# A change to a kernel

A Trainium2 kernel in raw Bass. Each change is traced through the code before it is run; then its result is given, and at the end why.

## The inputs

From the reference program:

~~~python
D_MODEL = 2048
BATCH = 1
SEQ = 256
DEPTH = 1
EPS = 1e-6
D_MIX = D_MODEL
RET_HEADS = 8
RET_DV = D_MIX // (2 * RET_HEADS)
RET_DK = RET_DV // 2
RET_CHUNK = 128
RET_W = RET_HEADS * RET_DV
NSA_HEADS = 8
NSA_GROUPS = 2
NSA_HPG = NSA_HEADS // NSA_GROUPS
NSA_DH = D_MIX // (2 * NSA_HEADS)
NSA_W = NSA_HEADS * NSA_DH
KV_W = NSA_GROUPS * NSA_DH
CMP_LEN = 32
CMP_STRIDE = 16
CMP_HIDDEN = 2 * NSA_DH
SEL_BLOCK = 64
SEL_TOPK = 16
SEL_QCHUNK = 32
WINDOW = 512
WIN_QBLOCK = 128
N_BUCKETS = 32
MAX_DISTANCE = 128
PEER_HEADS = 8
PEER_NKEYS = 128
PEER_N = PEER_NKEYS * PEER_NKEYS
PEER_DQ = 256
PEER_TOPK = 16
PEER_TOKCHUNK = 128
SPLITS = (RET_HEADS * RET_DK, RET_HEADS * RET_DK, RET_W, RET_W, NSA_W, 6 * KV_W, 3 * NSA_HEADS)
IN_COLS = 2 * RET_HEADS * RET_DK + 2 * RET_W + NSA_W + 6 * KV_W + 3 * NSA_HEADS
kernel_name = 'hybrid_retnet_nsa_peer'
_drawn_inputs = setup_inputs
def setup_inputs(seed: int = 0) -> dict:
    key = jax.random.key(seed)
    ks = jax.random.split(key, 16)
    nrm = jax.random.normal
    f32 = jnp.float32
    return {
        'x': nrm(ks[0], (BATCH, SEQ, D_MODEL), f32),
        'norm1_g': 1.0 + 0.02 * nrm(ks[1], (DEPTH, D_MODEL), f32),
        'w_in': nrm(ks[2], (DEPTH, D_MODEL, IN_COLS), f32) * D_MODEL ** -0.5,
        'rel_bias': 0.5 * nrm(ks[3], (N_BUCKETS, NSA_HEADS), f32),
        'ret_gn_g': 1.0 + 0.02 * nrm(ks[4], (DEPTH, RET_W), f32),
        'cmp_pe': 0.2 * nrm(ks[5], (DEPTH, 2, CMP_LEN, NSA_DH), f32),
        'cmp_w1': nrm(ks[6], (DEPTH, 2, CMP_LEN * NSA_DH, CMP_HIDDEN), f32) * (CMP_LEN * NSA_DH) ** -0.5,
        'cmp_w2': nrm(ks[7], (DEPTH, 2, CMP_HIDDEN, NSA_DH), f32) * CMP_HIDDEN ** -0.5,
        'nsa_out_g': 1.0 + 0.02 * nrm(ks[8], (DEPTH, NSA_W), f32),
        'w_out': nrm(ks[9], (DEPTH, D_MIX, D_MODEL), f32) * D_MIX ** -0.5,
        'norm2_g': 1.0 + 0.02 * nrm(ks[10], (DEPTH, D_MODEL), f32),
        'peer_wq': nrm(ks[11], (DEPTH, D_MODEL, PEER_HEADS * PEER_DQ), f32) * D_MODEL ** -0.5,
        'peer_subkeys': nrm(ks[12], (DEPTH, 2, PEER_NKEYS, PEER_DQ // 2), f32) * (PEER_DQ // 2) ** -0.5,
        'peer_u': nrm(ks[13], (DEPTH, PEER_N, D_MODEL), f32) * D_MODEL ** -0.5,
        'peer_v': 0.5 * nrm(ks[14], (DEPTH, PEER_N, D_MODEL), f32),
        'norm_f_g': 1.0 + 0.02 * nrm(ks[15], (D_MODEL,), f32),
    }
def setup_inputs(seed=0):
    import zlib
    import numpy as np
    out = dict(_drawn_inputs(seed))
    spreads = {}
    factors = {}
    for name, (base, spread) in spreads.items():
        noise = np.random.default_rng([zlib.crc32(name.encode()), seed]).standard_normal(out[name].shape)
        drawn = base * np.exp(spread * noise) if base else spread * noise
        out[name] = __import__('jax').numpy.asarray(drawn.astype(out[name].dtype))
    for name, factor in factors.items():
        out[name] = (out[name] * factor).astype(out[name].dtype)
    return out
~~~

## The kernel

This version passes the check below. Parts that the changes do not touch are left out, as marked.

~~~python
import math
from contextlib import ExitStack
import concourse.bass as bass
import numpy as np
from concourse import mybir
F32 = mybir.dt.float32
F32R = mybir.dt.float32r
U32 = mybir.dt.uint32
ALU = mybir.AluOpType
ACT = mybir.ActivationFunctionType
AX = mybir.AxisListType
P = 128
T = 256
D = 2048
KT = D // P
EPS = 1e-6
RET_HEADS, RET_DK = 8, 64
NSA_HEADS, GROUPS, DH = 8, 2, 128
HPG = NSA_HEADS // GROUPS
CMP_LEN, CMP_STRIDE = 32, 16
NCMP = (T - CMP_LEN) // CMP_STRIDE + 1
CPAD = 16
N_BUCKETS, MAX_DISTANCE = 32, 128
NEG = -1e30
PH, PK, NKEYS = 8, 16, 128
GROUP_J = 8
# ... lines 27 to 29 left out
RAW = 4
PAIRS = 8
M_OUT1, M_OUT2, M_WQ, M_PEER = 44, 52, 60, 76
HALF = NKEYS // 2
def m_u(half): return M_PEER + 2 * HALF * half
def m_v(half): return m_u(half) + HALF
def raw_at(m): return m + 8 if not isinstance(m, int) or m >= PAIRS + 8 else m if m < PAIRS else PAIRS + 2 * (m - PAIRS)
def v_halves(half): return 2 * HALF * half
TD = 192
TS = T - TD
SLOTS = PH * PK
PAIR_TILES = SLOTS * TS // P
GROUP = 4
ROUTED = 32
GATE_BLOCKS, BATCHES = HALF - ROUTED, TD // 8
GATED_EARLY = ROUTED
# ... lines 46 to 49 left out
def pair_items():
    rows = [("u", GROUP * q + x) for q in range(2) for x in range(GROUP)]
# ... lines 52 to 55 left out
ITEMS = pair_items()
# ... lines 57 to 82 left out
    out = np.zeros((N_BUCKETS + 1, len(dist)), np.float32)
    out[np.where(dist >= 0, buckets(dist), N_BUCKETS), np.arange(len(dist))] = 1.0
    return out
# ... lines 86 to 92 stand in the diff
    swap = np.zeros((P, P), np.float32)
    half = RET_DK // 2
    for m in range(P):
# ... lines 96 to 117 left out
def build(nc, a, out):
    with ExitStack() as ctx:
        def sb(name, shape, dt=F32):
            return ctx.enter_context(nc.sbuf_tensor(name, shape, dt))
        def sem(name):
            return ctx.enter_context(nc.semaphore(name))
        bank = [ctx.enter_context(nc.psum_tensor(f"bank{b}", [P, 512], F32)) for b in range(8)]
        def at(name, words, shape, dt=F32):
            return nc.alloc_sbuf_tensor_at(name, shape, dt, offset=SBUF_0 + 4 * words)
# ... lines 127 to 133 stand in the diff
        onehots_sb = at("onehots_sb", 20480, [P, 4096])
        res_back = at("res_back", 20480, [P, 4096])
# ... lines 136 to 142 stand in the diff
        choiceT = at("choiceT", 50432, [P, 3, T])
        base = at("base", 51200, [P, 3 * P + 3 * TS])
        subk = at("subk", 51776, [P, 2, NKEYS])
        gains = at("gains", 52032, [P, 2 * KT + 16])
        gate = at("gate", 52080, [P, 2, 3 * NSA_HEADS])
        small = at("small", 52128, [P, 72])
        rstd = at("rstd", 52200, [P, T])
        pairs = at("pairs", 52456, [P, 2, PAIR_TILES])
# ... lines 151 to 157 stand in the diff
        eps, rb = small[:, 32:33], small[:, 40:48]
        proj = arena[:, 0:W_IN_TILES * T]
        def tile(f, n=1): return proj[:, f * T:(f + n) * T]
        rv_tok = arena[:, 11264:13312].rearrange("p (t n) -> p t n", t=2)
        v_tok = arena[:, 13312:14336].rearrange("p (t n) -> p t n", t=2)
# ... lines 163 to 193 left out
        def ysq(c):
            at = (4096, 4608, 13312, 13824)[c]
            return arena[:, at:at + 512]
        xn = hT[:, :].rearrange("p (k t) -> p k t", k=KT)
# ... lines 198 to 206 left out
        cab = arena[:, 14336:14848].rearrange("p (s n) -> p s n", s=2)
        cab_u = arena[:, 14336:14848].bitcast(U32).rearrange("p (s n) -> p s n", s=2)
        choice = arena[:, 14848:15616].rearrange("p (s t n) -> p s t n", s=3, t=2)
        picked = arena[:, 15616:15872].rearrange("p (x n) -> p x n", x=2)
# ... lines 211 to 224 stand in the diff
        x_loaded = [sem(f"x_loaded{x}") for x in range(4)]
        bias_in_loaded, gains_loaded, base_loaded, wg_loaded, mid_loaded, decay_loaded, xres_loaded = (
            sem(s) for s in ("bias_in_loaded", "gains_loaded", "base_loaded", "wg_loaded", "mid_loaded", "decay_loaded", "xres_loaded"))
        consts_ready, act_hi_ready, act_lo_ready, sq_ready, ss_ready, log_ready, rstd_ready, xn_ready, sq_summed, sq_step, unscaled = (
            sem(s) for s in ("consts_ready", "act_hi_ready", "act_lo_ready", "sq_ready", "ss_ready", "log_ready", "rstd_ready", "xn_ready",
                             "sq_summed", "sq_step", "unscaled"))
        rows_ready, rows_copied, rows_stored, bias_loaded, cbias_ready, cbias_copied = (
            sem(s) for s in ("rows_ready", "rows_copied", "rows_stored", "bias_loaded", "cbias_ready", "cbias_copied"))
        wg_hi_ready, wg_lo_ready, gate_acc, gate_scaled, gate_turned, gate_exp, gate_step, gate_ready = (
            sem(s) for s in ("wg_hi_ready", "wg_lo_ready", "gate_acc", "gate_scaled", "gate_turned", "gate_exp", "gate_step", "gate_ready"))
        blk_ready, gelu_ready, hid_turned, hid_ready, kc_acc, kc_copied, zeroed, wide_ready, vc_acc, vch_ready, v_turned, v_copied = (
            sem(s) for s in ("blk_ready", "gelu_ready", "hid_turned", "hid_ready", "kc_acc", "kc_copied", "zeroed", "wide_ready", "vc_acc", "vch_ready",
# ... lines 237 to 239 left out
        s_acc, s_biased, s_max, s_nmax, p_exp, p_rec, p_coef, p_ready, pT_acc, pT_copied, pv_done, o_copied = (
            sem(s) for s in ("s_acc", "s_biased", "s_max", "s_nmax", "p_exp", "p_rec", "p_coef", "p_ready", "pT_acc",
                             "pT_copied", "pv_done", "o_copied"))
        swapped, rot_sin, rot_cos, rotated, rv_turned, rv_copied = (
            sem(s) for s in ("swapped", "rot_sin", "rot_cos", "rotated", "rv_turned", "rv_copied"))
        osq_ready, oss_acc, olog, orstd, mixed = (sem(s) for s in ("osq_ready", "oss_acc", "olog", "orstd", "mixed"))
        r_acc, r_decayed, y_acc, y_copied, yc_acc, yc_copied, ysq_ready, yss_acc, ylog, yrstd, silu_ready, ynorm = (
            sem(s) for s in ("r_acc", "r_decayed", "y_acc", "y_copied", "yc_acc", "yc_copied", "ysq_ready", "yss_acc", "ylog",
                             "yrstd", "silu_ready", "ynorm"))
        res_stored, q_scores, q_copied, route, route_exp, choices_ready, ch_turned, ch_copied = (
            sem(s) for s in ("res_stored", "q_scores", "q_copied", "route", "route_exp", "choices_ready", "ch_turned", "ch_copied"))
# ... lines 251 to 267 stand in the diff
        units = 2 * NSA_HEADS
        UNIT0, ROT, TURN_V, RET0 = 20, 36, 38, 41
        u_rows, v_rows = a["u_rows"], a["v"].rearrange("i j d -> (i j) d")
        block = ctx.enter_context(nc.Block())
        @block.sync
        def _(sp):
            def load(src, n):
                sp.dma_start(raw[:, n % RAW, :], src).then_inc(raw_loaded[n % RAW], 16)
# ... lines 276 to 313 left out
            for s in range(RAW):
                if s == 2:
                    sp.wait_ge(act_lo_ready, KT + 4)
# ... lines 317 to 321 left out
            with sp.Fori(0, KT // RAW) as lap:
                for s in range(RAW):
                    load_after(a["wq"][RAW * lap + s], RAW * lap + (M_WQ - RAW + s), s)
            def load_after_block(src, done, s):
# ... lines 326 to 337 stand in the diff
                    for s in range(RAW):
                        load_after_block(a["u"][RAW * lap + (HALF * half + s)], RAW * lap + (m_u(half) - RAW + s + 1), s)
                def load_v(mv, s):
# ... lines 341 to 347 stand in the diff
                first = 0 if half == 0 else HALF // GROUP_J - GATED_EARLY // GROUP_J
                for q in range(early):
                    for r in range(GROUP_J):
                        load_v(GROUP_J * q + r, r % RAW)
                        if half == 0 and q == 0 and r == 3:
                            sp.wait_ge(gate_rows, BATCHES)
                            sp.wait_ge(res_stored, 16)
                            sp.dma_start(res_back[:, :], res_dram).then_inc(res_loaded, 16)
                    if q == 1:
                        for s in range(2):
                            sp.wait_ge(gate_stored[s], 16 * (TD // 32))
                        for g in range(2):
                            load_gates(g, g)
                for q in range(early, HALF // GROUP_J):
                    x = first + q - early
                    if x >= 2:
                        sp.wait_ge(gated, GROUP_J * (x - 1))
# ... lines 365 to 381 stand in the diff
            pool.dma_start(rows_dram, head_rows.unsqueeze(1).to_broadcast([NSA_HEADS, P, BIAS_W])).then_inc(rows_stored, 16)
            pool.wait_ge(rows_stored, 16)
            pool.wait_ge(block_done, PAIRS)
            for part in range(2):
                first = P * (1 - part)
                skew = bass.AP(tensor=rows_dram.tensor, offset=P - 1 + first,
                               ap=[[BIAS_W - 1, P], [P * BIAS_W, NSA_HEADS], [1, P * (part + 1)]])
                pool.dma_start(bias[:, :, P * part:P * part + P * (part + 1)], skew).then_inc(bias_loaded, 16)
            pool.wait_ge(acc_evacuated, M_WQ)
# ... lines 391 to 396 left out
            def fetch(i):
                kind, j = ITEMS[i]
# ... lines 399 to 404 left out
            def store_gates(x):
                pool.wait_ge(gate_evac, 2 * x + 2)
                t0 = 16 * x
# ... lines 408 to 410 left out
            for b in range(PAIRS_LISTED, 4 * HALF):
                r = b - ROUTED
                if b == ROUTED:
                    pool.wait_ge(ch_copied, 3)
                if b == HALF + 8:
# ... lines 416 to 424 stand in the diff
                for i in ahead:
                    fetch(i)
        @block.tensor
        def _(pe):
            mm = nc.tensor.matmul
# ... lines 430 to 459 left out
            rows = N_BUCKETS + 1
# ... lines 461 to 490 left out
            for j in range(8):
                kind, q, slot = j // 4, j % 4, 2 * (j % 2) + 1
                weights_block(PAIRS + j, j)
                pe.wait_ge(raw_loaded[slot], 16 * (PAIRS // RAW + 1 + j // 2))
                for l in range(8):
                    at = (CMP_LEN * kind + 8 * q + l) * 30
# ... lines 497 to 521 left out
            for tt in range(2):
                for h in range(NSA_HEADS):
                    at, g = (tt * 8 + h) * CPAD, h // HPG
# ... lines 525 to 547 left out
            def weigh(u):
                h, branch = u // 2, u % 2
                g, dst = h // HPG, bank[6 + h % 2]
                at = branch * T + g * DH
# ... lines 552 to 559 left out
            def r_scores(h):
                part = slice(RET_DK * (h % 2), RET_DK * (h % 2 + 1))
# ... lines 562 to 655 left out
            with pe.Fori(1, KT // RAW) as lap:
                for s in range(RAW):
                    weights_block(RAW * lap + (M_WQ + s), s)
# ... lines 659 to 674 stand in the diff
                    for x in range(8):
                        tt, g0 = 1 - x // 4, 4 * (x % 4)
# ... lines 677 to 710 left out
            def gate_batch(b):
# ... lines 712 to 715 left out
                for t in range(8):
                    last = mm(bank[4 + 2 * (b % 2) + t // 4][:, (t % 4) * P:(t % 4 + 1) * P],
                              onehot[:, b % 2, 0, t, :], onehot[:, b % 2, 1, t, :], start=True, stop=True)
                last.then_inc(gate_rows, 1)
            for r in range(GATE_BLOCKS):
# ... lines 721 to 726 stand in the diff
                        u_block(r, r, 1, opening=(r == 0))
# ... lines 728 to 775 stand in the diff
                        for j in range(4):
# ... lines 777 to 796 stand in the diff
            def round_block(m, s, raw_slot, laps):
                ac.wait_ge(raw_loaded[raw_slot], 16 * laps)
                if not (isinstance(m, int) and m < 2):
                    ac.wait_ge(block_done, m - 1)
                do(hi[:, s % 2, :], raw[:, raw_slot, :], ACT.Copy).then_inc(hi_ready, 1)
# ... lines 802 to 804 left out
            def round_lap(m, lap, s, base_lap):
                ac.wait_ge(raw_loaded[s], 16 * lap + 16 * base_lap)
                ac.wait_ge(block_done, m - 1)
                do(hi[:, s % 2, :], raw[:, s, :], ACT.Copy).then_inc(hi_ready, 1)
            def rsqrt(src, dst, width, logged, ready, count):
                do(dst, src, ACT.Ln, bias=eps, scale=1.0 / width).then_inc(logged, 1)
                ac.wait_ge(logged, count)
                do(dst, dst, ACT.Exp, scale=-0.5).then_inc(ready, 1)
# ... lines 813 to 862 left out
            def exps(u):
# ... lines 864 to 866 left out
                do(pw[:, u % 2, P:3 * P], pw[:, u % 2, P:3 * P], ACT.Exp, bias=st[:, 3:4],
                   accum_out=st[:, 5:6]).then_inc(p_exp, 1)
# ... lines 869 to 942 left out
            def evacuate(m, s, dst, func):
                ac.wait_ge(block_done, m + 1)
                do(dst, bank[s % 2][:, 0:T], func).then_inc(acc_evacuated, 1)
# ... lines 946 to 948 left out
            with ac.Fori(1, KT // RAW) as lap:
                for s in range(RAW):
                    m = RAW * lap + (M_WQ + s)
                    round_lap(m, lap, s, (M_WQ + 8) // RAW + 1)
                    evacuate(RAW * lap + (M_WQ + s - 1), s - 1, qT[:, bass.ds(RAW * T * lap + (s - 1) * T, T)], ACT.Copy)
# ... lines 954 to 960 stand in the diff
                    cols = hcol[:, GROUP * q:GROUP * (q + 1)]
                    do(cols, cols, ACT.Gelu_apprx_tanh).then_inc(hcol_ready, 1)
            for x in range(8):
                ac.wait_ge(q_scores, x + 1)
                do(sc[:, 1 - x // 4, 4 * (x % 4):4 * (x % 4) + 4, :].rearrange("p g k -> p (g k)"),
                   bank[2 + x % 6][:, :], ACT.Copy).then_inc(q_copied, 1)
            for c in range(4):
                ac.wait_ge(res_spread, c + 1)
                do(acc[:, c * 512:(c + 1) * 512], bank[(4, 5, 2, 3)[c]][:, :], ACT.Copy, scale=0.5).then_inc(acc_begun, 1)
# ... lines 970 to 972 left out
            for c in range(4):
                do(xs[:, c * 512:(c + 1) * 512], bank[4 + c][:, :], ACT.Copy).then_inc(xs_ready, 1)
            def round_v(half, mv):
                s, n = mv % RAW, m_v(half) + 8 + mv
# ... lines 977 to 983 stand in the diff
                    do(hi[:, s % 2, cols], raw[:, s, cols], ACT.Copy).then_inc(v_hi_ready, 1)
            def gate_copy(b):
# ... lines 986 to 988 left out
                for x in range(2):
                    dst = gs[:, b // 2 % 2, 0:STORED_GROUPS * 16 * GROUP_J].rearrange("p (g t j) -> p t g j", g=STORED_GROUPS, t=16)
                    t0 = 8 * (b % 2) + 4 * x
# ... lines 992 to 1009 left out
            for half in range(2):
# ... lines 1011 to 1016 left out
                for mv in range(HALF):
                    if mv:
                        round_v(half, mv)
                    weights = hidden[:, mv * TD:(mv + 1) * TD]
# ... lines 1021 to 1043 stand in the diff
            def rest_block(m, s, raw_slot):
                dv.wait_ge(hi_ready, m + 1)
                vec.tensor_tensor(lo[:, s % 2, :], raw[:, raw_slot, :], hi[:, s % 2, :].bitcast(F32), ALU.subtract).then_inc(lo_ready, 1)
            def rest_static(m):
                rest_block(m, m, raw_at(m) % RAW)
            def rest_act(hi_count, k0, k1, src):
                dv.wait_ge(act_hi_ready, hi_count)
                vec.tensor_tensor(act[:, k0:k1, T:2 * T], src, act[:, k0:k1, 0:T].bitcast(F32), ALU.subtract).then_inc(act_lo_ready, 1)
            def scaled(m, s, dst):
                dv.wait_ge(block_done, m + 1)
                vec.tensor_tensor(dst, bank[s % 2][:, 0:T], rstd[:, :], ALU.mult).then_inc(acc_evacuated, 1)
# ... lines 1055 to 1291 left out
            done = {"route": 0, "items": 0}
# ... lines 1293 to 1297 left out
            def pair_item():
                i = done["items"]
                done["items"] += 1
                kind, j = ITEMS[i]
# ... lines 1302 to 1304 left out
                if kind == "v" and j % GROUP == 0:
                    q = j // GROUP
                    dv.wait_ge(hcol_ready, q + 1)
                    cols = slice(GROUP * q, GROUP * (q + 1))
# ... lines 1309 to 1340 left out
            def route_tokens(tt, items):
# ... lines 1342 to 1364 left out
                cols = slice(tt * P, (tt + 1) * P)
# ... lines 1366 to 1407 left out
            def apply_gates(b):
                dv.wait_ge(gate_rows, b + 1)
                for x in range(2):
                    t0 = 8 * b + 4 * x
                    rows = bank[4 + 2 * (b % 2) + x][:, :].rearrange("p (t n) -> p n t", t=4)[:, 0:GATED_EARLY, :]
                    part = hidden[:, 0:GATED_EARLY * TD].rearrange("p (n t) -> p n t", t=TD)[:, :, t0:t0 + 4]
                    last = vec.tensor_tensor(part, rows, part, ALU.mult)
                last.then_inc(gate_applied, 1)
            dv.wait_ge(acc_evacuated, M_PEER + GATED_EARLY)
# ... lines 1417 to 1420 left out
                items_to(items_by(ROUTED + b - 1))
            apply_gates(BATCHES - 1)
            items_to(items_by(HALF - 1))
# ... lines 1424 to 1430 stand in the diff
                    if x >= 0:
                        g, r = x // GROUP_J % 2, x % GROUP_J
                        if r == 0:
# ... lines 1434 to 1439 stand in the diff
                                          gs[:, g, 0:TD * GROUP_J].rearrange("p (t j) -> p t j", j=GROUP_J)[:, :, r],
                                          ALU.mult).then_inc(gated, 1)
                    for part in range(2):
                        cols = slice(part * 1024, (part + 1) * 1024)
                        dv.wait_ge(v_hi_ready, v_halves(half) + 2 * mv + part + 1)
                        vec.tensor_tensor(lo[:, mv % 2, cols], raw[:, mv % RAW, cols], hi[:, mv % 2, cols].bitcast(F32),
# ... lines 1446 to 1476 stand in the diff
    import concourse.bacc as _bacc
    from concourse.bass_utils import run_bass_kernel_spmd as _run
# ... lines 1479 to 1482 left out
    def cols(g):
        return _np.asarray(g).reshape(-1, P).T
    x, w_in = _np.asarray(x), _np.asarray(w_in)[0]
    base, mid, decay, onehots = constants()
# ... lines 1487 to 1512 left out
~~~

## The check

Each version is built for the chip and then run in the instruction-level simulator with its race detector on. The run must end, and the outputs must be finite and agree with the reference within bounds. A version can fail by a data race, a semaphore race, a deadlock, NaN or inf, wrong values, a read of memory that it has not written, or a refusal by the build. The simulator fills memory that was never written with NaN and refuses most reads of bytes that still belong to an earlier tile.

## Change 1, to the kernel above

~~~diff
--- before.py
+++ after.py
@@ -86,7 +86,7 @@
 def constants():
     eye = np.eye(P, dtype=np.float32)
     fold = np.zeros((P, 3, TS), np.float32)
-    fold[:, 1, :] = eye[:, 0:TS] + eye[:, TS:P]
+    fold[:, 1, :] = fold[:, 2, :] = eye[:, 0:TS] + eye[:, TS:P]
     base = np.concatenate([eye, np.ones((P, P), np.float32), np.tile(np.arange(P, dtype=np.float32), (P, 1)),
                            fold.reshape(P, 3 * TS)], 1)
     center = eye - 1.0 / P
@@ -127,7 +127,6 @@
         raw = at("raw", 0, [P, RAW, D])
         hi = at("hi", 8192, [P, 2, D], F32R)
         lo = at("lo", 12288, [P, 2, D], F32R)
-        kept = at("kept", 12288, [P, 2 * D])
         act = at("act", 16384, [P, KT, 2 * T], F32R)
         xs = at("xs", 16384, [P, D])
         acc = at("acc", 18432, [P, D])
@@ -136,7 +135,6 @@
         hT = at("hT", 24576, [P, 4096])
         arena = at("arena", 28672, [P, 16384])
         rows_sb = [at(f"rows_sb{b}", (20480, 22528, 40960, 43008)[b], [P, D]) for b in range(4)]
-        kept_back = at("kept_back", 40960, [P, 2 * D])
         gs = at("gs", 45056, [P, 2, 2048])
         wm = at("wm", 49152, [P, 2, 2 * TD], F32R)
         wmt = at("wmt", 49920, [P, 512])
@@ -151,7 +149,7 @@
         hcol = at("hcol", 52584, [P, PAIR_TILES])
         wcol = at("wcol", 52648, [P, PAIR_TILES])
         ident, ones, iota = base[:, 0:P], base[:, P:2 * P], base[:, 2 * P:3 * P]
-        fold_low, fold_high = base[:, 3 * P + TS:3 * P + 3 * TS], base[:, 3 * P:3 * P + 2 * TS]
+        fold_rows, fold_both = base[:, 3 * P + TS:3 * P + 2 * TS], base[:, 3 * P + TS:3 * P + 3 * TS]
         pair_rows, pair_gates = pairs[:, 0, :].bitcast(U32), pairs[:, 1, :]
         g1, g2 = gains[:, 0:KT], gains[:, KT:2 * KT]
         gn_g, out_g = gains[:, 2 * KT:2 * KT + 8], gains[:, 2 * KT + 8:2 * KT + 16]
@@ -211,14 +209,13 @@
         picked_u = arena[:, 15616:15744].bitcast(U32)
         picked_f = arena[:, 15872:16000]
         onehot = onehots_sb[:, :].rearrange("p (b s n j) -> p b s n j", b=2, s=2, n=8)
-        fold_in = arena[:, 0:2048]
-        fin = arena[:, 2048:6144]
-        squares = arena[:, 6144:10240]
+        fin_third, fin_second, fin_first = arena[:, 0:1024], arena[:, 1024:2048], arena[:, 2048:4096]
+        squares = arena[:, 4096:8192]
+        norm_row, norm_pairs = hT[:, 0:D], hT[:, D:D + 1024]
         hidden = arena[:, 0:HALF * TD]
         rows_dram = nc.dram_tensor("bias_rows", (NSA_HEADS, P, BIAS_W), F32, kind="Internal").ap()
         res_dram = nc.dram_tensor("residual", (P, 4096), F32, kind="Internal").ap()
         gate_dram = nc.dram_tensor("gate_matrix", (STORED_GROUPS, P, TD, GROUP_J), F32, kind="Internal").ap()
-        half_dram = nc.dram_tensor("half_sums", (P, 2 * D), F32, kind="Internal").ap()
         raw_loaded = [sem(f"raw_loaded{s}") for s in range(RAW)]
         hi_ready, lo_ready, block_done, cmp_done, acc_evacuated = (
             sem(s) for s in ("hi_ready", "lo_ready", "block_done", "cmp_done", "acc_evacuated"))
@@ -251,17 +248,18 @@
         exp_due, res_spread, xs_spread, acc_begun, xs_ready, picked_ready, pairs_loaded = (
             sem(s) for s in ("exp_due", "res_spread", "xs_spread", "acc_begun", "xs_ready", "picked_ready", "pairs_loaded"))
         rows_fetched = [sem(f"rows_fetched{b}") for b in range(4)]
-        dots_ready, hcol_ready, wcol_ready, acc_step, res_added, half_stored, half_loaded = (
-            sem(s) for s in ("dots_ready", "hcol_ready", "wcol_ready", "acc_step", "res_added", "half_stored", "half_loaded"))
+        dots_ready, hcol_ready, wcol_ready, acc_step, res_added = (
+            sem(s) for s in ("dots_ready", "hcol_ready", "wcol_ready", "acc_step", "res_added"))
         v_hi_ready, v_lo_ready, v_half_done = (sem(s) for s in ("v_hi_ready", "v_lo_ready", "v_half_done"))
         gate_applied = sem("gate_applied")
-        fold_ready, folded, fin_added = (sem(s) for s in ("fold_ready", "folded", "fin_added"))
+        v_second_done, folded, fin_gained, fin_ss, fin_scaled = (
+            sem(s) for s in ("v_second_done", "folded", "fin_gained", "fin_ss", "fin_scaled"))
         onehots_ready, gate_rows, gate_evac, res_loaded = (
             sem(s) for s in ("onehots_ready", "gate_rows", "gate_evac", "res_loaded"))
         gate_stored = [sem(f"gate_stored{s}") for s in range(2)]
         gate_loaded = [sem(f"gate_loaded{s}") for s in range(2)]
-        gated, wm_hi, wm_lo, half_kept, sums_done, fin_sq, fin_sum, fin_log, fin_rstd, fin_ready, gf_loaded, out_stored = (
-            sem(s) for s in ("gated", "wm_hi", "wm_lo", "half_kept", "sums_done", "fin_sq", "fin_sum", "fin_log", "fin_rstd",
+        gated, wm_hi, wm_lo, sums_done, fin_sq, fin_sum, fin_log, fin_rstd, fin_ready, gf_loaded, out_stored = (
+            sem(s) for s in ("gated", "wm_hi", "wm_lo", "sums_done", "fin_sq", "fin_sum", "fin_log", "fin_rstd",
                              "fin_ready", "gf_loaded", "out_stored"))
         def stats(u):
             return small[:, 48 + 8 * (u % 2):56 + 8 * (u % 2)]
@@ -326,12 +324,13 @@
                 sp.wait_ge(block_done, done)
                 sp.dma_start(raw[:, s, :], src).then_inc(raw_loaded[s], 16)
             def load_after_v(src, done, s):
-                sp.wait_ge(v_lo_ready, done)
+                sp.wait_ge(v_lo_ready, 2 * done)
+                sp.wait_ge(v_second_done, done)
                 sp.dma_start(raw[:, s, :], src).then_inc(raw_loaded[s], 16)
             for half in range(2):
                 for s in range(RAW):
                     if half:
-                        load_after_v(a["u"][HALF + s], 2 * (HALF - RAW + s) + 2, s)
+                        load_after_v(a["u"][HALF + s], HALF - RAW + s + 1, s)
                     else:
                         load_after(a["u"][s], M_PEER - RAW + s, s)
                 with sp.Fori(1, HALF // RAW) as lap:
@@ -341,7 +340,7 @@
                     if isinstance(mv, int) and mv < RAW:
                         load_after_block(a["v"][:, mv + HALF * half, :], m_v(half) - RAW + mv + 1, s)
                     else:
-                        load_after_v(a["v"][:, mv + HALF * half, :], 2 * mv + (v_halves(half) - 2 * RAW + 2), s)
+                        load_after_v(a["v"][:, mv + HALF * half, :], mv + (HALF * half - RAW + 1), s)
                 def load_gates(q, g):
                     sp.dma_start(gs[:, g, 0:TD * GROUP_J], gate_dram[q].rearrange("i t j -> i (t j)")).then_inc(gate_loaded[g], 16)
                 early = GATED_EARLY // GROUP_J if half == 0 else 0
@@ -365,17 +364,25 @@
                         load_gates(x, x % 2)
                     for r in range(GROUP_J):
                         load_v(GROUP_J * q + r, r % RAW)
-            sp.wait_ge(acc_step, PAIR_TILES)
-            sp.wait_ge(half_stored, 16)
-            sp.dma_start(kept_back[:, :], half_dram).then_inc(half_loaded, 16)
+            def store_pair(t0, src, count):
+                for x in range(2):
+                    sp.wait_ge(fin_ready, count)
+                    to = out[t0:t0 + TS, :].rearrange("t (c x n) -> t c x n", c=2, x=2)[:, :, x, :]
+                    sp.dma_start(to, src[TS * x:TS * (x + 1), :].rearrange("t (c n) -> t c n", c=2)).then_inc(out_stored, 16)
             sp.wait_ge(block_done, m_v(1) + 8)
-            sp.dma_start(hT[:, 0:D], a["norm_f"]).then_inc(gf_loaded, 16)
-            for tt in range(2):
-                for part in range(2):
-                    sp.wait_ge(fin_ready, 4 * tt + 2 * part + 2)
-                    cols = slice(part * D // 2, (part + 1) * D // 2)
-                    sp.dma_start(out[tt * P:(tt + 1) * P, cols], fin[:, tt * D:(tt + 1) * D][:, cols]).then_inc(out_stored, 16)
-            sp.wait_ge(out_stored, 64)
+            sp.dma_start(norm_row, a["norm_f"]).then_inc(gf_loaded, 16)
+            for x in range(2):
+                sp.dma_start(norm_pairs[TS * x:TS * (x + 1), :].rearrange("p (c n) -> p c n", c=2),
+                             a["norm_f"][0:TS, :].rearrange("p (c x n) -> p c x n", c=2, x=2)[:, :, x, :]).then_inc(gf_loaded, 16)
+            store_pair(P + TS, fin_third, 1)
+            store_pair(P, fin_second, 2)
+            for dc in (2, 0, 3, 1):
+                if dc < 2:
+                    sp.wait_ge(fin_scaled, dc + 1)
+                else:
+                    sp.wait_ge(fin_ready, dc + 1)
+                sp.dma_start(out[0:P, dc * 512:(dc + 1) * 512], fin_first[:, dc * 512:(dc + 1) * 512]).then_inc(out_stored, 16)
+            sp.wait_ge(out_stored, 128)
         @block.gpsimd
         def _(pool):
             pool.wait_ge(rows_copied, 1)
@@ -416,9 +423,6 @@
                     pool.wait_ge(res_added, 1)
                 if 6 <= r < 6 + BATCHES and r % 2 == 0:
                     store_gates(r // 2 - 3)
-                if b == 2 * HALF:
-                    pool.wait_ge(half_kept, 8)
-                    pool.dma_start(half_dram, kept[:, :]).then_inc(half_stored, 16)
                 ahead = range(items_by(b - 1), items_by(b))
                 if ahead:
                     pool.wait_ge(block_done, M_PEER + b - 1 - GATHER_LEAD)
@@ -659,16 +663,14 @@
             def u_block(r, s, half, opening=False):
                 m = r + m_u(half)
                 pe.wait_ge(raw_loaded[s], (r - s) * (16 // RAW) + 16 * ((m_u(half) + 8) // RAW + 1))
-                if opening and half:
-                    pe.wait_ge(half_kept, 2)
-                else:
+                if not opening:
                     pe.wait_ge(acc_evacuated, r + (M_PEER + HALF * half - 1))
                 for k in range(KT):
-                    last = mm(bank[s % 2][:, 0:TD], raw[:, s, k * P:(k + 1) * P], xn[:, k, 0:TD], start=(k == 0), stop=(k == KT - 1))
+                    last = mm(bank[6 * half + s % 2][:, 0:TD], raw[:, s, k * P:(k + 1) * P], xn[:, k, 0:TD], start=(k == 0), stop=(k == KT - 1))
                 last.then_inc(block_done, 1)
             pe.wait_ge(xn_ready, KT)
             for r in range(RAW):
-                u_block(r, r, 0, opening=(r == 0))
+                u_block(r, r, 0)
                 if r == 0:
                     pe.wait_ge(decay_loaded, 32)
                     pe.wait_ge(acc_evacuated, M_PEER)
@@ -721,6 +723,12 @@
                 u_block(ROUTED + r, (ROUTED + r) % RAW, 0)
                 if 1 <= r <= BATCHES:
                     gate_batch(r - 1)
+            def sum_over_pairs(free, col, count):
+                pe.wait_ge(fin_sq, count)
+                pe.wait_ge(fin_gained, count)
+                for x in range(2):
+                    last = mm(bank[free][:, col:col + 1], fold_both, small[:, col + x:col + x + 1], start=(x == 0), stop=(x == 1))
+                last.then_inc(fin_ss, 1)
             for half in range(2):
                 if half:
                     for r in range(RAW):
@@ -728,48 +736,43 @@
                     with pe.Fori(1, HALF // RAW) as lap:
                         for s in range(RAW):
                             u_block(RAW * lap + s, s, 1)
-                    pe.wait_ge(half_kept, 8)
                 else:
                     pe.wait_ge(gate_evac, BATCHES)
                     pe.wait_ge(gate_applied, BATCHES)
-                def v_block(mv, s, opening=False, closing=False):
+                def v_block(mv, s, opening=False, closing=False, gates_applied=False):
+                    pe.wait_ge(raw_loaded[s], (mv - s) * (16 // RAW) + 16 * ((m_v(half) + 8) // RAW + 1))
+                    if gates_applied:
+                        second = hidden[:, mv * TD + P:(mv + 1) * TD]
+                    else:
+                        pe.wait_ge(gated, mv + (HALF * half + 1 - GATED_EARLY))
+                        second = wmt[:, (s % 2) * TD + P:(s % 2 + 1) * TD]
+                    for dc in range(4):
+                        rows = slice(TS * (dc % 2), TS * (dc % 2 + 1))
+                        last = mm(bank[4 + dc // 2][rows, :], second, raw[:, s, dc * 512:(dc + 1) * 512],
+                                  start=opening, stop=closing, skip_group_check=True)
+                    last.then_inc(v_second_done, 1)
                     pe.wait_ge(wm_hi, mv + (HALF * half + 1))
                     pe.wait_ge(wm_lo, mv + (HALF * half + 1))
-                    w, vh, vl = wm[:, s % 2, :], hi[:, s % 2, :], lo[:, s % 2, :]
-                    whole, packed, rest = w[:, 0:P], w[:, P:2 * P], w[:, 2 * P:3 * P]
-                    def split_loaded(part):
-                        pe.wait_ge(v_hi_ready, 2 * mv + (v_halves(half) + 1 + part))
-                        pe.wait_ge(v_lo_ready, 2 * mv + (v_halves(half) + 1 + part))
-                    def second_tile(dc):
-                        cols = slice(dc * 512, (dc + 1) * 512)
-                        mm(bank[4 + dc][:, :], packed, vh[:, cols], start=opening, stop=False, skip_group_check=True)
-                        return mm(bank[4 + dc][0:TS, :], packed[:, 0:TS], vl[:, cols], start=False, stop=closing, skip_group_check=True)
-                    def first_tile(dc):
+                    if opening:
+                        pe.wait_ge(acc_evacuated, M_PEER + HALF)
+                    whole, rest, vh, vl = wm[:, s % 2, 0:P], wm[:, s % 2, P:2 * P], hi[:, s % 2, :], lo[:, s % 2, :]
+                    for dc in range(4):
+                        if dc % 2 == 0:
+                            pe.wait_ge(v_hi_ready, 2 * mv + (v_halves(half) + 1 + dc // 2))
+                            pe.wait_ge(v_lo_ready, 2 * mv + (v_halves(half) + 1 + dc // 2))
                         cols = slice(dc * 512, (dc + 1) * 512)
                         mm(bank[dc][:, :], whole, vl[:, cols], start=opening, stop=False, skip_group_check=True)
                         mm(bank[dc][:, :], whole, vh[:, cols], start=False, stop=False, skip_group_check=True)
-                        return mm(bank[dc][:, :], rest, vh[:, cols], start=False, stop=closing, skip_group_check=True)
-                    if closing:
-                        for dc in range(4):
-                            if dc % 2 == 0:
-                                split_loaded(dc // 2)
-                            second_tile(dc).then_inc(sums_done, 1)
-                        for dc in range(4):
-                            last = first_tile(dc)
-                            if dc < 3:
-                                last.then_inc(sums_done, 1)
-                    else:
-                        for dc in range(4):
-                            if dc % 2 == 0:
-                                split_loaded(dc // 2)
-                            second_tile(dc)
-                            last = first_tile(dc)
-                            if dc == 1:
-                                last.then_inc(v_half_done, 1)
+                        last = mm(bank[dc][:, :], rest, vh[:, cols], start=False, stop=closing, skip_group_check=True)
+                        if dc == 1:
+                            last.then_inc(v_half_done, 1)
+                        elif closing and dc < 3:
+                            last.then_inc(sums_done, 1)
+                        if closing and dc == 2:
+                            sum_over_pairs(7, 2, 4)
                     last.then_inc(block_done, 1)
-                pe.wait_ge(acc_evacuated, M_PEER + HALF * (half + 1))
                 for s in range(RAW):
-                    v_block(s, s, opening=(s == 0))
+                    v_block(s, s, opening=(half == 0 and s == 0), gates_applied=(half == 0))
                 if half == 0:
                     pe.wait_ge(res_loaded, 16)
                     for dc in range(4):
@@ -777,20 +780,28 @@
                             k = 4 * dc + j
                             mm(bank[dc][:, j * P:(j + 1) * P], res_back[:, k * T:k * T + P],
                                ident, start=False, stop=False, skip_group_check=True)
-                            last = mm(bank[4 + dc][0:TS, j * P:(j + 1) * P], res_back[:, k * T + P:k * T + TD],
-                                      ident, start=False, stop=False, skip_group_check=True)
+                    for c in range(2):
+                        for j in range(4):
+                            for x in range(2):
+                                k = 8 * c + 4 * x + j
+                                last = mm(bank[4 + c][TS * x:TS * (x + 1), j * P:(j + 1) * P], res_back[:, k * T + P:k * T + TD],
+                                          ident, start=False, stop=False, skip_group_check=True)
                     last.then_inc(res_added, 1)
-                with pe.Fori(1, HALF // RAW - 1) as lap:
+                    for mv in range(RAW, GATED_EARLY):
+                        v_block(mv, mv % RAW, gates_applied=True)
+                with pe.Fori(GATED_EARLY // RAW if half == 0 else 1, HALF // RAW - 1) as lap:
                     for s in range(RAW):
                         v_block(RAW * lap + s, s)
                 for s in range(RAW):
-                    v_block(HALF - RAW + s, s, closing=(s == RAW - 1))
-            pe.wait_ge(acc_step, PAIR_TILES)
-            for dc in range(4):
-                pe.wait_ge(fold_ready, dc + 1)
-                cols = slice(dc * 512, (dc + 1) * 512)
-                mm(bank[4 + dc][:, :], fold_high, acc[:, cols], start=True, stop=False)
-                mm(bank[4 + dc][:, :], fold_low, fold_in[:, cols], start=False, stop=True).then_inc(folded, 1)
+                    v_block(HALF - RAW + s, s, closing=(half == 1 and s == RAW - 1))
+                    if half == 1 and s == 0:
+                        pe.wait_ge(acc_step, PAIR_TILES)
+                        for dc in range(4):
+                            last = mm(bank[6 + dc // 2][TS * (dc % 2):TS * (dc % 2 + 1), :], fold_rows, acc[:, dc * 512:(dc + 1) * 512],
+                                      start=True, stop=True)
+                        last.then_inc(folded, 1)
+                    if half == 1 and s == 2:
+                        sum_over_pairs(6, 0, 2)
         @block.scalar
         def _(ac):
             do = nc.scalar.activation
@@ -954,7 +965,7 @@
             evacuate(M_PEER - 1, 1, qT[:, (KT - 1) * T:KT * T], ACT.Copy)
             def hidden_block(half, r):
                 ac.wait_ge(block_done, m_u(half) + r + 1)
-                do(hidden[:, r * TD:(r + 1) * TD], bank[r % 2][:, 0:TD], ACT.Gelu_apprx_tanh).then_inc(acc_evacuated, 1)
+                do(hidden[:, r * TD:(r + 1) * TD], bank[6 * half + r % 2][:, 0:TD], ACT.Gelu_apprx_tanh).then_inc(acc_evacuated, 1)
             def pair_gelus(b):
                 for q in gelus_at(b):
                     ac.wait_ge(dots_ready, GROUP * (q + 1))
@@ -977,7 +988,7 @@
                 ac.wait_ge(raw_loaded[s], 16 * (n // RAW + 1))
                 for part in range(2):
                     if part == 0 and mv >= 2:
-                        ac.wait_ge(v_half_done, (HALF - 1) * half + mv - 1)
+                        ac.wait_ge(v_half_done, HALF * half + mv - 1)
                     else:
                         ac.wait_ge(block_done, m_v(half) + mv - 1)
                     cols = slice(part * 1024, (part + 1) * 1024)
@@ -1021,23 +1032,36 @@
                     if half or mv >= GATED_EARLY:
                         ac.wait_ge(gated, mv + (HALF * half + 1) - GATED_EARLY)
                         weights = wmt[:, (mv % 2) * TD:(mv % 2 + 1) * TD]
-                    do(wm[:, mv % 2, 0:TD], weights, ACT.Copy).then_inc(wm_hi, 1)
+                    do(wm[:, mv % 2, 0:P], weights[:, 0:P], ACT.Copy).then_inc(wm_hi, 1)
                     pair_gelus((2 * half + 1) * HALF + mv)
-                if half == 0:
-                    ac.wait_ge(block_done, m_v(0) + HALF)
-                    for b in range(8):
-                        do(kept[:, b * 512:(b + 1) * 512], bank[b][:, :], ACT.Copy).then_inc(half_kept, 1)
-            for b in range(8):
-                tt = b // 4
-                if tt == 0:
-                    ac.wait_ge(fin_added, b + 1)
-                    do(squares[:, b * 512:(b + 1) * 512], fin[:, b * 512:(b + 1) * 512], ACT.Square, accum_out=small[:, b:b + 1]).then_inc(fin_sq, 1)
+            def square(src, x):
+                do(squares[:, x * 512:(x + 1) * 512], src, ACT.Square, accum_out=small[:, x:x + 1]).then_inc(fin_sq, 1)
+            nc.scalar.preload_act_table_set("natural_log_exp_and_others")
+            ac.wait_ge(folded, 1)
+            for c in range(2):
+                square(bank[6 + c][:, :], c)
+            ac.wait_ge(fin_ss, 1)
+            rsqrt(bank[6][:, 0:1], small[:, 8:9], D, fin_log, fin_rstd, 1)
+            ac.wait_ge(v_second_done, 2 * HALF)
+            for c in range(2):
+                square(bank[4 + c][:, :], 2 + c)
+            for dc in range(4):
+                if dc == 1:
+                    ac.wait_ge(v_half_done, 2 * HALF)
+                elif dc == 3:
+                    ac.wait_ge(fin_ss, 2)
+                    rsqrt(bank[7][:, 2:3], small[:, 9:10], D, fin_log, fin_rstd, 2)
+                    ac.wait_ge(block_done, m_v(1) + HALF)
                 else:
-                    ac.wait_ge(folded, b - 3)
-                    do(squares[:, b * 512:(b + 1) * 512], bank[b][:, :], ACT.Square, accum_out=small[:, b:b + 1]).then_inc(fin_sq, 1)
-                if b % 4 == 3:
-                    ac.wait_ge(fin_sum, tt + 1)
-                    rsqrt(small[:, 8 + tt:9 + tt], small[:, 10 + tt:11 + tt], D, fin_log, fin_rstd, tt + 1)
+                    ac.wait_ge(sums_done, dc // 2 + 1)
+                square(bank[dc][:, :], 4 + dc)
+            ac.wait_ge(fin_sum, 1)
+            rsqrt(small[:, 12:13], small[:, 10:11], D, fin_log, fin_rstd, 3)
+            ac.wait_ge(fin_rstd, 3)
+            ac.wait_ge(fin_gained, 7)
+            for dc in range(2):
+                first = fin_first[:, dc * 512:(dc + 1) * 512]
+                do(first, first, ACT.Copy, scale=small[:, 10:11]).then_inc(fin_scaled, 1)
         @block.vector
         def _(dv):
             vec = nc.vector
@@ -1424,7 +1448,6 @@
             for half in range(2):
                 if half:
                     items_to(items_by(3 * HALF - 1))
-                    dv.wait_ge(half_stored, 16)
                 for mv in range(HALF):
                     gated_rows = hidden[:, mv * TD:(mv + 1) * TD]
                     x = mv + HALF * half - GATED_EARLY
@@ -1434,6 +1457,7 @@
                             dv.wait_ge(gate_loaded[g], 16 * (x // (2 * GROUP_J) + 1))
                         if x >= 2:
                             dv.wait_ge(wm_lo, x - 1 + GATED_EARLY)
+                            dv.wait_ge(v_second_done, x - 1 + GATED_EARLY)
                         dv.wait_ge(acc_evacuated, M_PEER + HALF * half + min(mv + 2, HALF))
                         gated_rows = wmt[:, (mv % 2) * TD:(mv % 2 + 1) * TD]
                         vec.tensor_tensor(gated_rows, hidden[:, mv * TD:(mv + 1) * TD],
@@ -1446,31 +1470,37 @@
                                           ALU.subtract).then_inc(v_lo_ready, 1)
                     dv.wait_ge(wm_hi, mv + (HALF * half + 1))
                     both = wm[:, mv % 2, :]
-                    vec.tensor_tensor(both[:, 2 * P:3 * P], gated_rows[:, 0:P], both[:, 0:P].bitcast(F32), ALU.subtract)
-                    vec.tensor_tensor(both[:, P + TS:2 * P], gated_rows[:, P:TD], both[:, P:P + TS].bitcast(F32),
-                                      ALU.subtract).then_inc(wm_lo, 1)
+                    vec.tensor_tensor(both[:, P:2 * P], gated_rows[:, 0:P], both[:, 0:P].bitcast(F32), ALU.subtract).then_inc(wm_lo, 1)
                     items_to(items_by((2 * half + 1) * HALF + mv - 1))
-            dv.wait_ge(gf_loaded, 16)
-            dv.wait_ge(half_loaded, 16)
-            for dc in range(4):
-                dv.wait_ge(sums_done, 7 + dc + 1)
-                vec.tensor_tensor(fold_in[:, dc * 512:(dc + 1) * 512], bank[4 + dc][:, :],
-                                  kept_back[:, D + dc * 512:D + (dc + 1) * 512], ALU.add).then_inc(fold_ready, 1)
-            for dc in range(4):
-                if dc < 3:
-                    dv.wait_ge(sums_done, 7 + 4 + dc + 1)
+            dv.wait_ge(gf_loaded, 48)
+            dv.wait_ge(folded, 1)
+            for c in range(2):
+                cols = slice(c * 512, (c + 1) * 512)
+                vec.tensor_tensor(fin_third[:, cols], bank[6 + c][:, :], norm_pairs[:, cols], ALU.mult).then_inc(fin_gained, 1)
+            dv.wait_ge(fin_rstd, 1)
+            dv.wait_ge(fin_gained, 2)
+            vec.tensor_scalar(fin_third, fin_third, small[:, 8:9], None, ALU.mult).then_inc(fin_ready, 1)
+            dv.wait_ge(v_second_done, 2 * HALF)
+            for c in range(2):
+                cols = slice(c * 512, (c + 1) * 512)
+                vec.tensor_tensor(fin_second[:, cols], bank[4 + c][:, :], norm_pairs[:, cols], ALU.mult).then_inc(fin_gained, 1)
+            for dc in range(3):
+                if dc == 1:
+                    dv.wait_ge(v_half_done, 2 * HALF)
                 else:
-                    dv.wait_ge(block_done, m_v(1) + HALF)
-                vec.tensor_tensor(fin[:, dc * 512:(dc + 1) * 512], bank[dc][:, :],
-                                  kept_back[:, dc * 512:(dc + 1) * 512], ALU.add).then_inc(fin_added, 1)
-            for tt in range(2):
-                dv.wait_ge(fin_sq, 4 * tt + 4)
-                vec.tensor_reduce(small[:, 8 + tt:9 + tt], small[:, 4 * tt:4 * tt + 4], AX.X, ALU.add).then_inc(fin_sum, 1)
-                dv.wait_ge(fin_rstd, tt + 1)
-                for b in range(4 * tt, 4 * tt + 4):
-                    src = bank[b][:, :] if tt else fin[:, b * 512:(b + 1) * 512]
-                    vec.scalar_tensor_tensor(out=fin[:, b * 512:(b + 1) * 512], in0=src, scalar=small[:, 10 + tt:11 + tt],
-                                             in1=hT[:, (b % 4) * 512:(b % 4 + 1) * 512], op0=ALU.mult, op1=ALU.mult).then_inc(fin_ready, 1)
+                    dv.wait_ge(sums_done, dc // 2 + 1)
+                cols = slice(dc * 512, (dc + 1) * 512)
+                vec.tensor_tensor(fin_first[:, cols], bank[dc][:, :], norm_row[:, cols], ALU.mult).then_inc(fin_gained, 1)
+            dv.wait_ge(fin_rstd, 2)
+            dv.wait_ge(fin_gained, 4)
+            vec.tensor_scalar(fin_second, fin_second, small[:, 9:10], None, ALU.mult).then_inc(fin_ready, 1)
+            dv.wait_ge(fin_sq, 8)
+            vec.tensor_reduce(small[:, 12:13], small[:, 4:8], AX.X, ALU.add).then_inc(fin_sum, 1)
+            dv.wait_ge(fin_rstd, 3)
+            dv.wait_ge(fin_gained, 7)
+            vec.tensor_scalar(fin_first[:, 1024:1536], fin_first[:, 1024:1536], small[:, 10:11], None, ALU.mult).then_inc(fin_ready, 1)
+            vec.scalar_tensor_tensor(out=fin_first[:, 1536:2048], in0=bank[3][:, :], scalar=small[:, 10:11], in1=norm_row[:, 1536:2048],
+                                     op0=ALU.mult, op1=ALU.mult).then_inc(fin_ready, 1)
 def kernel(x, norm1_g, w_in, rel_bias, ret_gn_g, cmp_pe, cmp_w1, cmp_w2, nsa_out_g, w_out, norm2_g, peer_wq,
            peer_subkeys, peer_u, peer_v, norm_f_g):
     import numpy as _np
~~~

### Trace

1. The hunks, in order.
- `constants`: `fold[:, 2, :]` now equals `fold[:, 1, :]`; `fold_rows` is [128,64], `fold_both` [128,128].
- `kept`, `kept_back`, `half_dram` and their semaphores go.
- `fin_third`/`fin_second`/`fin_first` take arena 0:4096, `squares` 4096:8192, `norm_row`/`norm_pairs` hT 0:3072.
- New semaphores: `v_second_done`, `fin_gained`, `fin_ss`, `fin_scaled`.
- SP: raw reuse also waits `v_second_done`; three norm loads, eight stores.
- Pool: the half-sum store goes.
- PE: half-1 U uses banks 6,7; the second token tile runs in fp32 into banks 4,5; residual layout follows; fold and pair sums move inside the last V blocks.
- ACT: `wm` copies 128 columns; new final squares and rsqrt.
- DVE: `wmt` reuse waits `v_second_done`; new final scaling.

2. Does the layout of tokens 128..191 agree everywhere? `v_block` writes chunk dc to `bank[4 + dc // 2]`, rows 64*(dc%2). The residual uses k = 8c+4x+j in bank 4+c, rows 64x, so chunk 2c+x. `store_pair` views out as "t (c x n)" and `norm_pairs` splits the same way. These agree, and `TD - P` is 64 rows.

3. Are the accumulation bits safe? Block 0 alone has start; in bank 4 its two start matmuls write partitions 0-63 and 64-127, separate quadrants, and the Trainium skill's PSUM page limits a start's clearing to written quadrants. Banks 0-5 then stay open through half-1 U, which writes only banks 6 and 7. Start partition 64 with 64 rows is a legal column tile.

4. Who last held banks 6 and 7 before half-1 U? `gate_batch` wrote banks 4..7, and PE waits `gate_evac` and `gate_applied` for BATCHES before V. Half-1 r=2 reuses bank 6 after `acc_evacuated >= M_PEER+65`, the evacuation of r=0; r=63 waits for M_PEER+126, which is r=61. Closed by the unconditional form of the wait.

5. `second` reads. For half 0, mv=0..31, it reads `hidden`, finished under `gate_applied`. At mv=32 it waits `gated >= 1`; half 1 mv=0 waits 33; mv=63 waits 96, the total. Loop laps are 8..14 in half 0, mv=32..59, then 60..63. `wmt` at x=2 (mv=34) waits `v_second_done >= 33`, block 32 complete. At x=95 it waits 126, half-1 block 61. The slots are protected.

6. Raw reuse: V mv=4 of half 0 waits `v_lo_ready >= 2` and `v_second_done >= 1`; U of half 1, s=3, waits 128 and 64. The new reader of `raw` is covered by the second wait.

7. `hi`/`lo`: `round_v` part 0 now waits `HALF*half + mv - 1`. All 64 blocks increment `v_half_done`, the closing one too, so half 1 mv=2 waits 65, block 0 of half 1. Columns 0:1024 belong to dc 0 and 1, exactly before the increment. `wm` columns 0:128 are rewritten after `block_done` of mv-2 through part 1 of `round_v`.

8. Does the removed `acc_evacuated` wait at half-1 V expose banks 6,7 to the fold? Mv=60 already waited `wm_hi`, which ACT raises after all its half-1 evacuations in program order; ACT is strict FIFO by the skill's engine pages. Closed.

9. Can PE stall at mv=60 on `acc_step >= PAIR_TILES`? PE has finished block 60. ACT can round mv=62 (`v_half_done >= 125`, block 60), but mv=63 needs 126. DVE can therefore reach `items_to(items_by(3*HALF + 61))` for mv=62, that is items_by(253), while its last call is items_by(254). If some item were listed only for 254 this would hang. `items_by` and `gelus_at` are among the left-out lines, so this stays a risk without a printed failure.

10. Final chain. PE after mv=62 waits `fin_sq >= 2` and `fin_gained >= 2`. ACT must get through mv=63: it needs block 61, done. DVE gates mv=63 on `v_second_done >= 126`, done. Both then see `folded`, and `fin_ss` reaches 1. In closing, PE waits for 4 and 4 after dc=2; ACT passes `fin_ss 1` and `v_second_done 128`, and DVE passes `fin_rstd 1`. Neither needs dc=3. `sums_done` is 1 at dc 0 and 2 at dc 2. Totals: `fin_sq` 8, `fin_gained` 7, `fin_ss` 2, `fin_rstd` 3, `fin_ready` 4, `out_stored` 8*16=128. No cycle.

11. Values: `fold_both` sums partitions p and p+64, and x sums both columns, so every partition gets the whole-row sum of squares over 2048. `rsqrt` divides by D. `acc` is folded over p mod 64. The first tile sums columns 4..7 after `fin_sq >= 8`. The scalars 8, 9, 10, 12 do not meet eps at 32 or `rb` at 40.

12. Arena: does ACT's `squares` at 4096 overwrite `hidden` still in use? ACT issues it after waiting for `gated` 96, DVE's last hidden read. DVE writes `fin_third` after its own loop and after `folded`, and half-1 PE reads only `wmt`. `rows_sb` 2 starts at arena word 12288, beyond 8192. `norm_row` lands after `block_done` m_v(1)+8, past every `xn` read; DVE waits `gf_loaded` 48, all three DMAs. Clean.

13. PSUM readers: after `folded`, ACT `square(bank[6])` and DVE `tensor_tensor(..., bank[6]...)` have nothing between them; banks 7, 4, 5, 0, 1, 2 repeat this. Nothing is written meanwhile: `sum_over_pairs` waits both counters before it writes bank 6 or 7. The PSUM page says two engines reading one bank and quadrant at once collide on silicon. As a data race it is read against read, with no changed bytes. Kept code comes near the same pattern: `apply_gates` reads a bank after `gate_rows` alone, and PE joins `gate_evac` and `gate_applied` separately; the start of `gate_copy` is left out. Whether the detector counts two reads is not settled by the lines.

14. Operands: one PSUM input per DVE instruction, the fp32 column of width 1 is within a bank, and `ACT.Copy` takes a [P,1] scale as the skill's ScalarE page allows.

15. Weighed: the layout, counts and reuse waits all close. Two risks remain, concurrent reads of a bank (B) and the early `acc_step` wait (D). The riskiest new access is the fp32 read of `raw` and `wmt`, closed by `sp.wait_ge(v_second_done, done)` and `dv.wait_ge(v_second_done, x - 1 + GATED_EARLY)`. The forecast is a pass.

Verdict before the run: it passes the check (chance of passing: 66 in 100).

### Result

The version failed with a data race.

~~~text
PsumBankConflict: PSUM bank conflict (core 0): DVE READ(bank6) and the earlier Activation READ(bank6) both use PSUM bank 6, partitions 0-31, and nothing orders them: the earlier instruction is Activation instruction #829 and engine DVE is only synchronized with Activation instructions through #828.
Prior Instruction I-10062 : ACT Activation wait:S[folded]>=1 out=[dt.float32@arena_58_set+4096:[[16384, 128], [1, 512]], dt.float32@small_71_set:[[72, 128], [1, 1]]] in=[dt.float32@bank6_set:[[512, 128], [1, 512]], 0, 1, 0] func=ActivationFunctionType.Square  update:S[fin_sq]++1
Current Instruction I-13189 : DVE TensorTensor wait:S[folded]>=1 out=[dt.float32@arena_58_set:[[16384, 128], [1, 512]]] in=[dt.float32@bank6_set:[[512, 128], [1, 512]], dt.float32@hT_57_set+2048:[[4096, 128], [1, 512]]] op=AluOpType.mult  update:S[fin_gained]++1
~~~

## Trying a fix

Step 13 names this fault. DVE I-13189 and ACT I-10062 both read bank 6 after `folded>=1`; DVE is synchronized with Activation only through #828, not #829. Each DVE read must wait for that bank's `fin_sq`, in banks 7, 4, 5, 0, 1, 2 too.

~~~diff
--- before.py
+++ after.py
@@ -1477,4 +1477,5 @@
             for c in range(2):
                 cols = slice(c * 512, (c + 1) * 512)
+                dv.wait_ge(fin_sq, c + 1)
                 vec.tensor_tensor(fin_third[:, cols], bank[6 + c][:, :], norm_pairs[:, cols], ALU.mult).then_inc(fin_gained, 1)
             dv.wait_ge(fin_rstd, 1)
@@ -1484,4 +1485,5 @@
             for c in range(2):
                 cols = slice(c * 512, (c + 1) * 512)
+                dv.wait_ge(fin_sq, c + 3)
                 vec.tensor_tensor(fin_second[:, cols], bank[4 + c][:, :], norm_pairs[:, cols], ALU.mult).then_inc(fin_gained, 1)
             for dc in range(3):
@@ -1491,4 +1493,5 @@
                     dv.wait_ge(sums_done, dc // 2 + 1)
                 cols = slice(dc * 512, (dc + 1) * 512)
+                dv.wait_ge(fin_sq, dc + 5)
                 vec.tensor_tensor(fin_first[:, cols], bank[dc][:, :], norm_row[:, cols], ALU.mult).then_inc(fin_gained, 1)
             dv.wait_ge(fin_rstd, 2)
~~~

ACT squares banks 6, 7, 4, 5, 0, 1, 2, 3, so counts 1 to 7 match the seven DVE reads; bank 3 already waits for 8. The new edges make no cycle: squares 3 to 7 need only `fin_ss` 1, which rests on `fin_gained` 2, and `fin_ss` 2 rests on `fin_gained` 4, reached after `fin_sq` 4. The remaining risk is a second fault later in the final chain, such as values or stores, which this conflict hid. Chance of passing: 86 in 100.

The patched version passed the check.

The run confirms that ordering the DVE reads behind `fin_sq` clears the conflict, with no second fault; the patched version was not run on a chip. It cures the fault, giving up overlapping same-bank reads. "must wait" is too strong: ACT waiting for `fin_gained` would also order a pair. "need only `fin_ss` 1" is false: those squares also wait for `v_second_done`, `v_half_done` or `sums_done`.

## Why change 1 failed

The Trainium skill's PSUM page decides it: two engines may not use one bank and quadrant at the same time, reads included. Before the change, the first tile was squared from `fin` in SBUF, and DVE read the folded second tile in PSUM only after `dv.wait_ge(fin_sq, 4 * tt + 4)`. A chip would be harmed when the reads overlap: the page measures ScalarE-read with VectorE-read collisions as an error with wrong data.

The trace in hindsight. Step 13 found the very pair and the right banks, and cited the rule, then discounted it: "As a data race it is read against read, with no changed bytes." The result files this PSUM bank conflict under data race, so changed bytes were never the test.

Its precedent also fails. `apply_gates` and PE's joint wait show two engines using gate banks, not that they read one bank unordered; `gate_copy`'s start was not seen. The removed tail was the apt comparison, since it put `fin_sq` before DVE's PSUM read.

Step 15 then ranked this as a mere risk, called the reads of `raw` and `wmt` the riskiest new access, and forecast a pass. Step 9's worry about `acc_step` did not occur: the patched version keeps that wait and its run ended. Step 4's "unconditional form of the wait" is wrong: the wait stands under `if not opening:`, and half-1 block 0, called with `opening=(r == 0)`, skips it; for that block bank 6 is covered by the waits on `gate_evac` and `gate_applied`.

To carry over. When a change lets two of TensorE, ScalarE and VectorE access the same PSUM bank and quadrant, check that semaphores order those accesses, even if both only read and even if they touch different columns.
